# A change to a kernel

A Trainium2 kernel in Tile for eight cores. Each change is traced through the code before it is run; then its result is given, and at the end why.

## The inputs

From the reference program:

~~~python
D_MODEL = 1024
BATCH = 1
SEQ = 512
DEPTH = 1
CTX_LEN = 256
GRID_W = 64
GLA_HEADS = 4
GLA_KEY = D_MODEL // 2
GLA_VAL = D_MODEL
GLA_DK = GLA_KEY // GLA_HEADS
GLA_DV = GLA_VAL // GLA_HEADS
GLA_RANK = 16
GLA_CHUNK = 64
GLA_GATE_NORM = 16.0
CONV_D = D_MODEL
CONV_K = 31
SGU_D = D_MODEL
SGU_GROUPS = 8
SGU_GC = SGU_D // SGU_GROUPS
SGU_CHUNK = 128
N_BRANCH = 3
D_FF = ((8 * D_MODEL + 3 * 256 - 1) // (3 * 256)) * 256
IN_SPLITS = (GLA_KEY, GLA_KEY, GLA_VAL, 2 * GLA_RANK, GLA_VAL, 2 * CONV_D, 2 * SGU_D, N_BRANCH * D_MODEL)
IN_COLS = sum(IN_SPLITS)
EPS = 1e-6
kernel_name = 'hybrid_gla_conv_sgu_dit_block'
_first_inputs = setup_float32
_narrow_inputs = setup_float32
~~~

## The kernel

This version passes the check below.

~~~python
import numpy as np
import ml_dtypes
from concourse import mybir
import concourse.bass as bass
BF = mybir.dt.bfloat16
F32 = mybir.dt.float32
A = mybir.AluOpType
ACT = mybir.ActivationFunctionType
AX = mybir.AxisListType
EPS = 1e-6
C8 = ("core_a", "core_b", "hbm")
C4 = ("core_a", "core_b")
D = 1024
T = 512
TC = 256
FM = (128, 128, 96)
def input_shard_spec():
    return {
        "conv_w": (None, None, C8),
        "conv_b": (None, C8),
        "sgu_ln_g": (None, C8),
        "sgu_ln_b": (None, C8),
        "gla_norm_g": (None, C8),
        "sgu_b": (None, C8, None),
        "sgu_ws": (None, C8, None, None),
        "gla_a_b": (None, None, C4),
        "gla_a_up": (None, None, None, C4),
    }
def _consts():
    i = np.arange(128)
    dirs = np.stack([i % 32 < 16, i % 32 > 15], axis=1)
    ident = np.eye(128)
    same = (i[:, None] // 64) == (i[None, :] // 64)
    mf = same & (i[:, None] <= i[None, :])
    mb = same & (i[:, None] > i[None, :])
    scan = np.ones((128, T))
    scan[:, ::64] = 0.0
    i32 = np.tile(np.eye(32), (4, 1))
    i64 = np.tile(np.eye(64), (2, 1))
    return np.concatenate([ident, dirs, mf, mb, scan, i32, 0.5 * i32, i64], axis=1).astype(ml_dtypes.bfloat16)
def _fold():
    i = np.arange(128)
    return (i[:, None] % 64 == i[None, :] % 64).astype(np.float32)
def kernel(tc, ins, outs):
    nc = tc.nc
    from contextlib import ExitStack
    with ExitStack() as es:
        sb = es.enter_context(tc.sbuf_pool(name="sb", bufs=1))
        wk = es.enter_context(tc.sbuf_pool(name="wk", bufs=2))
        w2 = es.enter_context(tc.sbuf_pool(name="w2", bufs=7))
        pp = es.enter_context(tc.psum_pool(name="pp", bufs=8))
        _body(tc, nc, ins, outs, sb, wk, w2, pp, es)
from contextlib import ExitStack
def _body(tc, nc, ins, outs, sb, wk, w2, pp, es):
    V, S, P = nc.vector, nc.scalar, nc.tensor
    out = outs[0]
    ins = {k: v[:] for k, v in ins.items()}
    def psum(shape, dt=F32):
        return pp.tile(shape, dt, tag="b", name="ps")
    x6 = es.enter_context(tc.sbuf_pool(name="x6", bufs=3))
    xp = [x6.tile([128, 2, D], BF, name="x6t") for t in range(3)]
    sp_order = [nc.sync.dma_start(out=xp[0][:], in_=ins["x"][0][0:256].rearrange("(t p) d -> p t d", p=128))]
    pid = nc.sync.partition_id()
    GA1 = sb.tile([128, 8, 4], F32, name="GA1")
    GA2 = sb.tile([128, 8, 4], F32, name="GA2")
    gS = sb.tile([128, 8, 8], F32, name="gS")
    cR = sb.tile([128, 8, 64], BF, name="cR")
    bR = sb.tile([128, 8, 64], BF, name="bR")
    oR = sb.tile([128, 8, 64], BF, name="oR")
    rR = sb.tile([128, 8, 64], BF, name="rR")
    GG = sb.tile([128, 8, 3, 64], BF, name="GG")
    gR = [GG[:].rearrange("p r b f -> p (r b) f")[:, 8 * i : 8 * i + 8, :] for i in range(3)]
    hR = [sb.tile([FM[j], 8, 64], BF, name="hR%d" % j) for j in range(3)]
    f4 = es.enter_context(tc.sbuf_pool(name="f4", bufs=4))
    e2 = es.enter_context(tc.sbuf_pool(name="e2", bufs=11))
    e1 = es.enter_context(tc.sbuf_pool(name="e1", bufs=8))
    w16 = es.enter_context(tc.sbuf_pool(name="w16", bufs=4))
    es1 = es.enter_context(ExitStack())
    state = {}
    def open_cc(stack, bufs):
        state["cc"] = stack.enter_context(
            tc.collective(replica_groups=[list(range(8))], shared_outs=[t if isinstance(t, bass.AP) else t[:] for t in bufs], sems=len(bufs))
        )
        state["sems"] = list(state["cc"].sems)
    open_cc(es1, [GA1, GA2, gS, cR, bR, oR, rR] + [GG[:, :, b, :] for b in range(3)])
    def a2a(dst, src):
        cc = state["cc"]
        s = state["sems"].pop(0)
        inc = cc.remote_dma_broadcast_einops(
            dst[:], src[:].rearrange("p (s f) -> p s f", s=8), remote_sem=s, rearrange="R p S f -> S p R f"
        )
        cc.wait_inc(s, inc, acquire=[dst[:]])
        return G.add(cc.last_trigger)
    def bcast(dst, src, pat):
        cc = state["cc"]
        s = state["sems"].pop(0)
        inc = cc.remote_dma_broadcast_einops(dst, src, remote_sem=s, repeat=pat)
        cc.wait_inc(s, inc, acquire=[dst])
        return G.add(cc.last_trigger)
    PH = {}
    class Chain:
        last = None
        def __getattr__(self, nm):
            f = getattr(nc.gpsimd, nm)
            def g(*a, **k):
                return self.add(f(*a, **k))
            return g
        def add(self, i):
            if self.last is not None:
                nosync(i.ins, self.last.ins)
            self.last = i
            return i
    G = Chain()
    def nosync(a, b):
        tc.add_manual_dep(
            a, b.name, mybir.DependencyInfo(mybir.DependencyClass.NoSync, mybir.DependencyReason.DATA), reason="act table"
        )
    def phase(n, name, after):
        p = S.preload_act_table_set(name)
        PH[n] = (p, [])
        for m in after:
            for i in PH[m][1]:
                nosync(p.ins, i.ins)
            nosync(p.ins, PH[m][0].ins)
    def act(n, *a, **k):
        i = S.activation(*a, **k)
        nosync(i.ins, PH[n][0].ins)
        PH[n][1].append(i)
        return i
    def spdma(**k):
        d = nc.sync.dma_start(**k)
        if sp_order:
            nosync(d.ins, sp_order[-1].ins)
        sp_order.append(d)
        return d
    w_in = ins["w_in"][0]
    w_ada = ins["w_ada"][0]
    def wslice(src, off, n, name):
        t = w2.tile([128, 8, n], BF, name="w2k") if n <= 128 else (x6 if n == 352 else sb).tile([128, 8, n], BF, name="x6t" if n == 352 else name)
        spdma(out=t[:], in_=src[:, bass.ds(off, n)].rearrange("(k p) c -> p k c", p=128))
        return t
    phase(0, "exp_and_others", [])
    cst = nc.inline_tensor(_consts(), name="cst")
    idt = sb.tile([128, 130], BF, name="idt")
    CR = sb.tile([16, 128], BF, name="CR")
    nc.scalar.dma_start(out=CR[0:8, :], in_=ins["c"].rearrange("o (k p) -> (o k) p", p=128))
    nc.scalar.dma_start(out=CR[8:16, :], in_=ins["c_ctx"].rearrange("(k p) -> k p", p=128))
    nc.scalar.dma_start(out=idt[:], in_=cst[:, 0:130])
    NCST = 256 + T + 128
    CST = sb.tile([128, NCST], BF, name="CST")
    ident = idt[:, 0:128]
    i64 = CST[:, 320 + T : 384 + T]
    maskf = CST[:, 0:128]
    maskb = CST[:, 128:256]
    scanm = CST[:, 256 : 256 + T]
    i32 = CST[:, 256 + T : 288 + T]
    i32h = CST[:, 288 + T : 320 + T]
    E1 = sb.tile([58, 128], BF, name="E1")
    xb = [xp[t // 2][:, t % 2, :] for t in range(6)]
    def xload(i, src):
        return spdma(out=xp[i][:], in_=src.rearrange("(t p) d -> p t d", p=128))
    nc.scalar.dma_start(out=xp[1][:], in_=ins["x"][0][256:512].rearrange("(t p) d -> p t d", p=128))
    nc.scalar.dma_start(out=E1[0:8, :], in_=ins["norm1_g"].rearrange("o (k p) -> (o k) p", p=128))
    nc.scalar.dma_start(out=E1[8:56, :], in_=ins["b_ada"][0].rearrange("(k p) -> k p", p=128))
    nc.scalar.dma_start(out=E1[56:58, :], in_=ins["gla_a_b"][0])
    wA1 = f4.tile([128, 8, 256], BF, name="f4t")
    spdma(out=wA1[:], in_=w_ada[:, bass.ds(pid * 256, 256)].rearrange("(k p) c -> p k c", p=128))
    aup = sb.tile([128, 2, 128], BF, name="aup")
    aupc = sb.tile([128, 128], BF, name="aupc")
    for j in range(4):
        nc.gpsimd.dma_start(out=aupc[32 * j : 32 * j + 32, :], in_=ins["gla_a_up"][0].rearrange("d q c -> (d q) c"))
    NR = 31 + 3 + 16
    VR = sb.tile([NR, 128], BF, name="VR")
    r0 = 0
    rows = {}
    def vrow(name, src, n):
        nonlocal r0
        rows[name] = r0
        G.dma_start(out=VR[r0 : r0 + n, :], in_=src)
        r0 += n
    q_off = (pid // 2) * 128
    wa = sb.tile([128, 8, 32], BF, name="wa")
    wa_dma = spdma(out=wa[:], in_=w_in[:, 2048:2080].rearrange("(k p) c -> p k c", p=128))
    wq = wslice(w_in, q_off, 128, "wq")
    xload(2, ins["ctx"][0])
    spdma(out=CST[:], in_=cst[:, 130:])
    wkk = wslice(w_in, q_off + 512, 128, "wkk")
    wv = wslice(w_in, pid * 128 + 1024, 128, "wv")
    wc2 = wslice(w_in, pid * 128 + 4128, 128, "wc2")
    wc1 = wslice(w_in, pid * 128 + 3104, 128, "wc1")
    wr = wslice(w_in, pid * 128 + 2080, 128, "wr")
    wsv = wslice(w_in, pid * 128 + 6176, 128, "wsv")
    wsr = sb.tile([128, 128], BF, name="wsr")
    spdma(out=wsr[:], in_=ins["sgu_ws"][0, 0])
    srow = sb.tile([1, 256], BF, name="srow")
    spdma(out=srow[:, 0:128], in_=ins["sgu_ln_b"])
    spdma(out=srow[:, 128:256], in_=ins["sgu_b"][0])
    wsu = wslice(w_in, pid * 128 + 5152, 128, "wsu")
    wgt = wslice(w_in, pid * 384 + 7200, 384, "wgt")
    wg = [wgt[:, :, b * 128 : b * 128 + 128] for b in range(3)]
    hTt = [sb.tile([128, 2, T], BF, name="hTt%d" % i) for i in range(4)]
    hct = [e2.tile([128, 4, TC], BF, name="e2t") for i in range(2)]
    def hT(k, sl=slice(0, T)):
        return hTt[k // 2][:, k % 2, sl]
    def hc(k, sl=slice(0, TC)):
        return hct[k // 4][:, k % 4, sl]
    win = []
    NWIN = [2]
    def paced(**k):
        d = spdma(**k)
        win.append(d)
        if len(win) > NWIN[0]:
            tc.add_manual_dep(
                d.ins,
                win[-1 - NWIN[0]].ins.name,
                mybir.DependencyInfo(mybir.DependencyClass.Sync, mybir.DependencyReason.DATA),
                reason="room for the exchanges between the loads",
            )
        return d
    def big(src):
        t = w16.tile([128, 8, D], BF, name="w16t")
        v = src.rearrange("(k p) c -> p k c", p=128)
        for i in range(4):
            paced(out=t[:, 2 * i : 2 * i + 2, :], in_=v[:, 2 * i : 2 * i + 2, :])
        return t
    xown = sb.tile([128, T], BF, name="xown")
    fgb = sb.tile([128, T], BF, name="fgb")
    for i in range(2):
        spdma(out=xown[64 * i : 64 * i + 64, :], in_=ins["x"][0][bass.ds(pid * 64, 64), i * T : i * T + T])
        spdma(out=fgb[64 * i : 64 * i + 64, :], in_=ins["final_g"][i * T : i * T + T].unsqueeze(0).to_broadcast([64, T]))
    fold_d = nc.inline_tensor(_fold(), name="fold_d")
    fold = sb.tile([128, 128], F32, name="fold")
    spdma(out=fold[:], in_=fold_d[:])
    wo = [big(ins["w_o_sgu"][0])]
    wA2 = w2.tile([128, 4, 256], BF, name="w2k"), w2.tile([128, 4, 256], BF, name="w2k")
    wA2b = w2.tile([128, 4, 256], BF, name="w2k"), w2.tile([128, 4, 256], BF, name="w2k")
    wA2 = (wA2, wA2b)
    for j in range(2):
        for i in range(2):
            spdma(
                out=wA2[j][i][:],
                in_=w_ada[i * 512 : i * 512 + 512, bass.ds(pid * 512 + 2048 + j * 256, 256)].rearrange(
                    "(k p) c -> p k c", p=128
                ),
            )
    wo += [big(ins["w_o_conv"][0])]
    wo += [big(ins["w_o_gla"][0])]
    wout = big(ins["w_out"][0])
    NWIN[0] = 3
    wfg = x6.tile([128, 8, 352], BF, name="x6t")
    wfu = x6.tile([128, 8, 352], BF, name="x6t")
    for w_, off in ((wfg, 0), (wfu, 2816)):
        for i in range(2):
            paced(
                out=w_[:, 4 * i : 4 * i + 4, :],
                in_=ins["w_ffn_in"][0][512 * i : 512 * i + 512, bass.ds(pid * 352 + off, 352)].rearrange(
                    "(k p) c -> p k c", p=128
                ),
            )
    v2w = sb.tile([128, T], BF, name="v2w")
    V.memset(v2w[:], 0.0)
    ones_b = sb.tile([128, 128], BF, name="ones_b")
    V.memset(ones_b[:], 1.0)
    ones_c = sb.tile([128, 1], BF, name="ones_c")
    V.memset(ones_c[:], 1.0)
    moments = sb.tile([128, 2], BF, name="moments")
    V.memset(moments[:, 0:1], -1.0 / D)
    V.memset(moments[:, 1:2], 1.0 / D)
    mhalf = sb.tile([128, 4], F32, name="mhalf")
    V.memset(mhalf[:], -0.5)
    epst = sb.tile([128, 1], F32, name="epst")
    V.memset(epst[:], EPS)
    def rsqrt(dst, src, mul=1.0 / D):
        G.tensor_scalar(dst, src, mul, EPS, A.mult, A.add)
        return G.tensor_tensor(dst, dst, mhalf[0 : dst.shape[0], 0 : dst.shape[1]], A.pow)
    def spread(vals, n):
        dg = wk.tile([64, n, 64], BF, name="dg")
        V.tensor_tensor(
            dg[:], ident[0:64, 0:64].unsqueeze(1).to_broadcast([64, n, 64]), vals.unsqueeze(2).to_broadcast([64, n, 64]), A.mult
        )
        ps = psum([128, n, 64])
        P.matmul(
            ps[:].rearrange("p a b -> p (a b)"), ones_b[0:64, :], dg[:].rearrange("p a b -> p (a b)"), start=True, stop=True
        )
        return ps
    ones_r = sb.tile([1, 128], BF, name="ones_r")
    V.memset(ones_r[:], 1.0)
    hcp = sb.tile([128, 8, 94], BF, name="hcp")
    V.memset(hcp[:], 0.0)
    a_sb = sb.tile([128, T + TC], BF, name="a_sb")
    v2 = e2.tile([128, 4, 2, 128], BF, name="e2t")
    V.memset(v2[:], 0.0)
    wps = psum([128, T])
    for i in range(9):
        P.matmul(wps[:], ones_b[:], v2w[:], start=True, stop=True)
    ce = sb.tile([16, 128], F32, name="ce")
    act(0, ce[:], CR[:], ACT.Tanh, scale=0.5)
    CS = sb.tile([16, 128], BF, name="CS")
    V.scalar_tensor_tensor(CS[:], ce[:], 1.0, CR[:], A.add, A.mult)
    ps = psum([128, 16], BF)
    P.transpose(ps[:], CS[:], ident[0:16, 0:16])
    CT = sb.tile([128, 2, 8], BF, name="CT")
    ctc = V.tensor_scalar_mul(CT[:].rearrange("p a b -> p (a b)"), ps[:], 0.5)
    pa = psum([128, 2, 2])
    for i in range(2):
        for k in range(8):
            pal = P.matmul(pa[:, i, :], wA1[:, k, i * 128 : i * 128 + 128], CT[:, :, k], start=(k == 0), stop=(k == 7))
    sA1 = sb.tile([128, 4], F32, name="sA1")
    sA1c = V.tensor_copy(sA1[:], pa[:].rearrange("p a b -> p (a b)"))
    bcast(GA1[:], sA1[:], "R p f -> S p R f")
    tc.add_manual_dep(
        wa_dma.ins,
        sA1c.ins.name,
        mybir.DependencyInfo(mybir.DependencyClass.Sync, mybir.DependencyReason.DATA),
        reason="loads behind the first exchange",
    )
    def vt(nm, n=1, o=0):
        return VT[:, rows[nm] + o : rows[nm] + o + n]
    VT = sb.tile([128, NR], F32, name="VT")
    for i in range(11):
        i_ = P.matmul(wps[:], ones_b[:], v2w[:], start=True, stop=True)
        if i == 0:
            nosync(i_.ins, pal.ins)
    ss = sb.tile([128, 6], F32, name="ss")
    rs = sb.tile([128, 6], F32, name="rs")
    a1 = sb.tile([128, 8, 2], F32, name="a1")
    sh1 = sb.tile([128, 8, 2], F32, name="sh1")
    ET = sb.tile([128, 58], F32, name="ET")
    def mod1():
        ps = psum([128, 58], BF)
        P.transpose(ps[:], E1[:], ident[0:58, 0:58])
        etc_ = V.tensor_copy(ET[:], ps[:])
        nosync(etc_.ins, state["scl0"].ins)
        return etc_
    def mod2():
        gav = GA1[:].rearrange("p r (i x) -> p (r i) x", i=2)
        i_ = V.tensor_tensor(sh1[:], gav[:, 0:8, :], ET[:, 8:16].unsqueeze(2).to_broadcast([128, 8, 2]), A.add)
        nosync(i_.ins, state["scl1"].ins)
        V.scalar_tensor_tensor(
            a1[:], gav[:, 8:16, :], 1.0, ET[:, 16:24].unsqueeze(2).to_broadcast([128, 8, 2]), A.add, A.add
        )
        a1i = V.tensor_tensor(a1[:], a1[:], ET[:, 0:8].unsqueeze(2).to_broadcast([128, 8, 2]), A.mult)
        return a1i
    def normal(i):
        for t in (2 * i, 2 * i + 1):
            junk = hTt[t % 4][:].rearrange("p a b -> p (a b)")
            if t % 2 == 0:
                sqa = S.activation(junk, xb[t], ACT.Square, accum_out=ss[:, t : t + 1])
            else:
                sq = V.scalar_tensor_tensor(junk, xb[t], 1.0, xb[t], A.mult, A.mult, accum_out=ss[:, t : t + 1])
                nosync(sq.ins, (ctc if i == 0 else sA1c).ins)
        rsqrt(rs[:, 2 * i : 2 * i + 2], ss[:, 2 * i : 2 * i + 2])
        for t in (2 * i, 2 * i + 1):
            scl = V.tensor_scalar(xb[t], xb[t], rs[:, t : t + 1], None, A.mult)
            if t == 2:
                nosync(scl.ins, mod1().ins)
        state["scl%d" % i] = scl
        return sqa, scl
    normal(0)
    sqa, scl = normal(1)
    a1i = mod2()
    vrow("conv_w", ins["conv_w"][0], 31)
    for nm in ("conv_b", "sgu_ln_g", "gla_norm_g"):
        vrow(nm, ins[nm], 1)
    cnb = f4.tile([128, 2, D], BF, name="f4t")
    DGc = cnb[:, 0, :].rearrange("p (a b) -> p a b", b=128)
    gbr = cnb[0:2, 1, :]
    G.dma_start(out=gbr[0:1, :], in_=ins["conv_ln_g"])
    G.dma_start(out=gbr[1:2, :], in_=ins["conv_ln_b"])
    for nm in ("norm2_g", "conv_ln_g"):
        vrow(nm, ins[nm].rearrange("o (k p) -> (o k) p", p=128), 8)
    pT = [psum([128, 2, T], BF) for kk in range(3)]
    pT3 = [psum([128, T], BF) for j in range(2)]
    def pt_(k):
        return pT[k // 2][:, k % 2, :] if k < 6 else pT3[k - 6][:]
    for th_ in range(2):
        for k in range(8):
            for t in (2 * th_, 2 * th_ + 1):
                P.transpose(pt_(k)[:, t * 128 : t * 128 + 128], xb[t][:, k * 128 : k * 128 + 128], ident)
    for k in range(8):
        if k in (0, 1, 6):
            hact = S.activation(hT(k), pt_(k), ACT.Identity, bias=sh1[:, k, 0:1], scale=a1[:, k, 0:1])
        else:
            hlast = V.tensor_scalar(hT(k), pt_(k), a1[:, k, 0:1], sh1[:, k, 0:1], A.mult, A.add)
    def proj(w, m=128, src=None, n=T, at=8, hook=None, after=None):
        src = hT if src is None else src
        ps = psum([m, n])
        last = after
        for k in range(8):
            if k == at:
                last = hook()
            i_ = P.matmul(ps[:], w[:, k, 0:m], src(k), start=(k == 0), stop=(k == 7))
            if last is not None:
                nosync(i_.ins, last.ins)
                last = None
        state["pe"] = i_
        return ps
    phase(1, "softplus_and_others", [0])
    nosync(PH[1][0].ins, sqa.ins)
    LG = f4.tile([128, 2, T], F32, name="f4t")
    nab = sb.tile([128, 2], F32, name="nab")
    i_ = V.tensor_scalar_mul(nab[:], ET[:, 56:58], -1.0)
    nosync(i_.ins, a1i.ins)
    G.tensor_tensor(
        aup[:], aupc[:].unsqueeze(1).to_broadcast([128, 2, 128]), idt[:, 128:130].unsqueeze(2).to_broadcast([128, 2, 128]), A.mult
    )
    def proj_a(src, n):
        ps = psum([128, n])
        for k in range(8):
            c_ = 32 * (k % 4)
            i_ = P.matmul(
                ps[c_ : c_ + 32, :], wa[:, k, :], src(k), start=(k < 4), stop=(k > 3), tile_position=(0, c_),
                skip_group_check=True,
            )
            if k == 0:
                nosync(i_.ins, state["pe"].ins)
        state["pe"] = i_
        return ps
    pq = proj(wq)
    pa_ = proj_a(hT, T)
    asc = V.tensor_copy(a_sb[:, 0:T], pa_[:])
    def decay():
        for d in range(2):
            z = psum([128, T])
            i_ = P.matmul(z[:], aup[:, d, :], a_sb[:, 0:T], start=True, stop=True)
            act(1, LG[:, d, :], z[:], ACT.Softplus, scale=-1.0, bias=nab[:, d : d + 1])
        return i_
    pk = proj(wkk, at=4, hook=decay, after=state["pe"])
    junk = hct[0][:].rearrange("p a b -> p (a b)")
    i_ = S.activation(junk, xb[4], ACT.Square, accum_out=ss[:, 4:5])
    nosync(i_.ins, hact.ins)
    junk = hct[1][:].rearrange("p a b -> p (a b)")
    i_ = V.scalar_tensor_tensor(junk, xb[5], 1.0, xb[5], A.mult, A.mult, accum_out=ss[:, 5:6])
    nosync(i_.ins, hlast.ins)
    nosync(asc.ins, i_.ins)
    rsqrt(rs[:, 4:6], ss[:, 4:6])
    for t in (4, 5):
        i_ = V.tensor_scalar(xb[t], xb[t], rs[:, t : t + 1], None, A.mult)
        nosync(i_.ins, hlast.ins)
    for kk in range(2):
        ps = psum([128, 4, TC], BF)
        for j in range(4):
            for t in range(2):
                k = kk * 4 + j
                P.transpose(ps[:, j, t * 128 : t * 128 + 128], xb[4 + t][:, k * 128 : k * 128 + 128], ident)
        for j in range(4):
            k = kk * 4 + j
            if kk == 0:
                S.activation(hc(k), ps[:, j, :], ACT.Identity, bias=sh1[:, k, 1:2], scale=a1[:, k, 1:2])
            else:
                V.tensor_scalar(hc(k), ps[:, j, :], a1[:, k, 1:2], sh1[:, k, 1:2], A.mult, A.add)
    pv = psum([128, 4, 128])
    for t in range(4):
        for k in range(8):
            pvl = P.matmul(pv[:, t, :], hT(k, slice(t * 128, t * 128 + 128)), wv[:, k, :], start=(k == 0), stop=(k == 7))
    vt_ = e1.tile([128, 4, 128], BF, name="e1t")
    S.copy(vt_[:], pv[:])
    G.tensor_copy(v2[0:64, :, 0, :], vt_[0:64, :, :])
    G.tensor_copy(v2[64:128, :, 1, :], vt_[64:128, :, :])
    CL = e2.tile([128, 2, TC], F32, name="e2t")
    state["pe"] = pvl
    pca = proj_a(hc, TC)
    V.tensor_copy(a_sb[:, T : T + TC], pca[:])
    def decay_ctx():
        z = psum([128, 2, TC])
        for d in range(2):
            i_ = P.matmul(z[:, d, :], aup[:, d, :], a_sb[:, T : T + TC], start=True, stop=True)
        for d in range(2):
            act(1, CL[:, d, :], z[:, d, :], ACT.Softplus, scale=-1.0, bias=nab[:, d : d + 1])
        return i_
    pc2 = proj(wc2, at=3, hook=decay_ctx, after=state["pe"])
    phase(2, "exp_and_others", [1])
    ps = psum([128, NR], BF)
    P.transpose(ps[:], VR[:], ident[0:NR, 0:NR])
    V.tensor_copy(VT[:], ps[:])
    DG = sb.tile([128, 31, 32], BF, name="DG")
    G.tensor_tensor(
        DG[:],
        i32h.unsqueeze(1).to_broadcast([128, 31, 32]),
        vt("conv_w", 31).unsqueeze(2).to_broadcast([128, 31, 32]),
        A.mult,
    )
    th = wk.tile([128, T], BF, name="th")
    act(2, th[:], pc2[:], ACT.Tanh, scale=0.5)
    pc1 = proj(wc1)
    V.scalar_tensor_tensor(
        hcp[:, :, 15:79],
        th[:].rearrange("p (r w) -> p r w", w=64),
        1.0,
        pc1[:].rearrange("p (r w) -> p r w", w=64),
        A.add,
        A.mult,
    )
    BC = f4.tile([128, 2, T], F32, name="f4t")
    V.tensor_tensor_scan(BC[:, 0, :], scanm, LG[:, 0, :], 0.0, A.mult, A.add)
    V.tensor_tensor_scan(BC[:, 1, ::-1], scanm, LG[:, 1, ::-1], 0.0, A.mult, A.add)
    EB = f4.tile([128, 2, T], F32, name="f4t")
    EN = LG
    QE = e2.tile([128, 2, T], BF, name="e2t")
    KE = e2.tile([128, 2, T], BF, name="e2t")
    for d in range(2):
        act(2, EN[:, d, :], BC[:, d, :], ACT.Exp, scale=1.0 / 16)
        V.tensor_tensor(KE[:, d, :], pk[:], EN[:, d, :], A.mult)
    for d in range(2):
        act(2, EB[:, d, :], BC[:, d, :], ACT.Exp, scale=-1.0 / 16)
        V.scalar_tensor_tensor(QE[:, d, :], pq[:], 128.0**-0.5, EB[:, d, :], A.mult, A.mult)
    KD = e2.tile([128, 2, T], BF, name="e2t")
    for d in range(2):
        G.tensor_tensor(
            KD[:, d, :].rearrange("p (n c) -> p n c", c=64),
            KE[:, d, :].rearrange("p (n c) -> p n c", c=64),
            EB[:, d, :].rearrange("p (n c) -> p n c", c=64)[:, :, 63 if d == 0 else 0].unsqueeze(2).to_broadcast([128, 8, 64]),
            A.mult,
        )
    G.tensor_tensor(
        DGc,
        ident.unsqueeze(1).to_broadcast([128, 8, 128]),
        vt("conv_ln_g", 8).unsqueeze(2).to_broadcast([128, 8, 128]),
        A.mult,
    )
    CB = e2.tile([128, 2, TC], F32, name="e2t")
    onest = sb.tile([128, TC], BF, name="onest")
    V.memset(onest[:], 1.0)
    for d in range(2):
        V.tensor_tensor_scan(CB[:, d, :], onest[:], CL[:, d, :], 0.0, A.mult, A.add)
    V.tensor_tensor(CB[:, 1, :], CB[:, 1, :], CL[:, 1, :], A.subtract)
    cbt = sb.tile([128, 1], F32, name="cbt")
    V.tensor_scalar_mul(cbt[:], CB[:, 0, TC - 1 : TC], -1.0 / 16)
    CW = CL
    act(2, CW[:, 0, :], CB[:, 0, :], ACT.Exp, scale=1.0 / 16, bias=cbt[:])
    act(2, CW[:, 1, :], CB[:, 1, :], ACT.Exp, scale=-1.0 / 16)
    pck = proj(wkk, 128, hc, TC)
    KC = e1.tile([128, 2, TC], BF, name="e1t")
    for d in range(2):
        V.tensor_tensor(KC[:, d, :], pck[:], CW[:, d, :], A.mult)
    pcv = psum([128, 2, 128])
    for t in range(2):
        for k in range(8):
            P.matmul(pcv[:, t, :], hc(k, slice(t * 128, t * 128 + 128)), wv[:, k, :], start=(k == 0), stop=(k == 7))
    vc = sb.tile([128, 2, 128], BF, name="vc")
    S.copy(vc[:], pcv[:])
    phase(3, "gelu_apprx_tanh_and_others", [2])
    psv = psum([128, 4, 128])
    for t in range(4):
        for k in range(8):
            P.matmul(psv[:, t, :], hT(k, slice(t * 128, t * 128 + 128)), wsv[:, k, :], start=(k == 0), stop=(k == 7))
    stS = sb.tile([128, 8], F32, name="stS")
    sv = e1.tile([128, 4, 128], BF, name="e1t")
    jk = sb.tile([128, 128], BF, name="jk")
    for t in range(4):
        act(3, sv[:, t, :], psv[:, t, :], ACT.Gelu_apprx_tanh, accum_out=stS[:, t : t + 1])
        V.scalar_tensor_tensor(jk[:], sv[:, t, :], 1.0, sv[:, t, :], A.mult, A.mult, accum_out=stS[:, 4 + t : 5 + t])
    bcast(gS[:], stS[:], "R p f -> S p R f")
    hg = sb.tile([128, 1], F32, name="hg")
    V.tensor_scalar_mul(hg[:], vt("gla_norm_g"), 0.5)
    pr = proj(wr)
    thr = wk.tile([128, T], BF, name="th")
    act(3, thr[:], pr[:], ACT.Tanh, scale=0.5)
    prg = sb.tile([128, T], BF, name="prg")
    V.tensor_scalar(prg[:], pr[:], hg[:], None, A.mult)
    sr = sb.tile([128, T], BF, name="sr")
    V.scalar_tensor_tensor(sr[:], thr[:], 1.0, prg[:], A.add, A.mult)
    a2a(rR, sr)
    ps = psum([128, 4, 128], BF)
    for d in range(2):
        for t in range(2):
            P.transpose(ps[:, d * 2 + t, :], KC[:, d, t * 128 : t * 128 + 128], ident)
    KCT = e1.tile([128, 4, 128], BF, name="e1t")
    V.tensor_copy(KCT[:], ps[:])
    ps = psum([128, 128], BF)
    P.transpose(ps[:], wsr[:], ident)
    wsT = sb.tile([128, 128], BF, name="wsT")
    V.tensor_copy(wsT[:], ps[:])
    ps = psum([128, 8, 128], BF)
    for d in range(2):
        for t in range(4):
            P.transpose(ps[:, d * 4 + t, :], KD[:, d, t * 128 : t * 128 + 128], ident)
    KT = e2.tile([128, 8, 128], BF, name="e2t")
    V.tensor_copy(KT[:], ps[:])
    pS0 = psum([128, 2, 128])
    for d in range(2):
        for t in range(2):
            P.matmul(pS0[:, d, :], KCT[:, d * 2 + t, :], vc[:, t, :], start=(t == 0), stop=(t == 1))
    SBt = [e2.tile([128, 8, 128], BF, name="e2t") for d in range(2)]
    for d in range(2):
        S.copy(SBt[d][:, 0 if d == 0 else 7, :], pS0[:, d, :])
    pcg = [psum([128, T]) for g in range(4)]
    for i in range(31):
        j = i % 4
        for g in range(4):
            rows_ = slice(32 * g, 32 * g + 32)
            P.matmul(
                pcg[g][32 * j : 32 * j + 32, :].rearrange("p (r w) -> p r w", w=64),
                DG[rows_, i, :],
                hcp[rows_, :, i : i + 64],
                start=(i < 4),
                stop=(i > 26),
                tile_position=(32 * g, 32 * j),
                skip_group_check=True,
            )
    cvs = x6.tile([128, 4, T], BF, name="x6t")
    for g in range(4):
        cvl = S.copy(cvs[:, g, :], pcg[g][:])
    ps = psum([1, 128])
    P.matmul(ps[:], ones_c[:], wsT[:], start=True, stop=True)
    rsum = sb.tile([1, 128], BF, name="rsum")
    V.tensor_copy(rsum[:], ps[:])
    AM = []
    for d in range(2):
        pA = psum([128, 4, 128])
        for t in range(4):
            sl = slice(t * 128, t * 128 + 128)
            P.matmul(pA[:, t, :], KE[:, d, sl], QE[:, d, sl], start=True, stop=True)
        am = e1.tile([128, 4, 128], BF, name="e1t")
        m = maskf if d == 0 else maskb
        V.tensor_tensor(am[:], pA[:], m.unsqueeze(1).to_broadcast([128, 4, 128]), A.mult)
        AM.append(am)
    ps = psum([128, 128])
    P.matmul(ps[:], srow[:, 0:128], rsum[:], start=True, stop=False)
    P.matmul(ps[:], ones_r[:], srow[:, 128:256], start=False, stop=True)
    TB = sb.tile([128, 128], F32, name="TB")
    V.tensor_copy(TB[:], ps[:])
    for i in (2,):
        pg = proj(wg[i])
        t = sb.tile([128, T], BF, name="gt%d" % i)
        gi = act(3, t[:], pg[:], ACT.Tanh, scale=0.5)
        if i == 2:
            nosync(gi.ins, cvl.ins)
        a2a(GG[:, :, i, :], t)
    pcv_ = psum([128, T])
    for g in range(4):
        P.matmul(
            pcv_[32 * g : 32 * g + 32, :], i32, cvs[:, g, :], start=True, stop=True, tile_position=(0, 32 * g),
            skip_group_check=True,
        )
    yc = sb.tile([128, T], BF, name="yc")
    S.activation(yc[:], pcv_[:], ACT.Identity, bias=vt("conv_b"))
    a2a(bR, yc)
    for half in range(2):
        for d in range(2):
            tp = half if d == 0 else 1 - half
            pU = psum([128, 2, 2, 128])
            for t2 in range(2):
                t = tp * 2 + t2
                P.matmul(
                    pU[:, t2, :, :], KT[:, d * 4 + t, :], v2[:, t, :, :], start=True, stop=True
                )
            order = range(4) if d == 0 else range(3, -1, -1)
            for j in order:
                n = tp * 4 + j
                last = 7 if d == 0 else 0
                if n == last:
                    continue
                col = n * 64 + (63 if d == 0 else 0)
                V.scalar_tensor_tensor(
                    SBt[d][:, n + 1 if d == 0 else n - 1, :], SBt[d][:, n, :], EB[:, d, col : col + 1],
                    pU[:, j // 2, j % 2, :], A.mult, A.add,
                )
    sst = sb.tile([128, 8], F32, name="sst")
    V.tensor_reduce(sst[:], gS[:].rearrange("p r n -> p n r"), AX.X, A.add)
    V.tensor_scalar_mul(sst[:], sst[:], 1.0 / D)
    svar = sb.tile([128, 4], F32, name="svar")
    V.tensor_tensor(svar[:], sst[:, 0:4], sst[:, 0:4], A.mult)
    V.tensor_tensor(svar[:], sst[:, 4:8], svar[:], A.subtract)
    rsqrt(svar[:], svar[:], 1.0)
    psu = proj(wsu)
    su = sb.tile([128, T], BF, name="su")
    act(3, su[:], psu[:], ACT.Gelu_apprx_tanh)
    pa2 = psum([128, 4])
    for n in range(4):
        for k in range(8):
            P.matmul(
                pa2[:, n : n + 1],
                wA2[n // 2][k // 4][:, k % 4, (n % 2) * 128 : (n % 2) * 128 + 128],
                CT[:, 0, k : k + 1],
                start=(k == 0),
                stop=(k == 7),
            )
    ad2 = sb.tile([128, 4], F32, name="ad2")
    V.tensor_copy(ad2[:], pa2[:])
    bcast(GA2[:], ad2[:], "R p f -> S p R f")
    for i in (1,):
        pg = proj(wg[i])
        t = sb.tile([128, T], BF, name="gt%d" % i)
        gi = act(3, t[:], pg[:], ACT.Tanh, scale=0.5)
        if i == 2:
            nosync(gi.ins, cvl.ins)
        a2a(GG[:, :, i, :], t)
    bsq = wk.tile([128, 8, 64], BF, name="bsq")
    bs_ = V.tensor_tensor(bsq[:], bR[:], bR[:], A.mult)
    svn = e1.tile([128, 4, 128], BF, name="e1t")
    for t in range(4):
        V.tensor_scalar(svn[:, t, :], sv[:, t, :], sst[:, t : t + 1], svar[:, t : t + 1], A.subtract, A.mult)
    psp = psum([128, 4, 128])
    for t in range(4):
        P.matmul(psp[:, t, :], svn[:, t, :], wsT[:], start=True, stop=True)
    sp = e1.tile([128, 4, 128], BF, name="e1t")
    i_ = V.scalar_tensor_tensor(
        sp[:], psp[:], vt("sgu_ln_g"), TB[:].unsqueeze(1).to_broadcast([128, 4, 128]), A.mult, A.add
    )
    nosync(i_.ins, bs_.ins)
    oC = sb.tile([128, T], BF, name="oC")
    V.tensor_tensor(oC[:], sp[:].rearrange("p a b -> p (a b)"), su[:], A.mult)
    a2a(cR, oC)
    pst = psum([64, 3])
    for k in range(8):
        P.matmul(pst[:, 0:2], bR[:, k, :], moments[:], start=(k == 0), stop=(k == 7))
    for k in range(8):
        P.matmul(pst[:, 2:3], bsq[:, k, :], moments[:, 1:2], start=(k == 0), stop=(k == 7))
    cs = sb.tile([64, 3], F32, name="cs")
    V.tensor_copy(cs[:], pst[:])
    cvar = sb.tile([64, 1], F32, name="cvar")
    V.scalar_tensor_tensor(cvar[:], cs[:, 0:1], cs[:, 1:2], cs[:, 2:3], A.mult, A.add)
    rsqrt(cvar[:], cvar[:], 1.0)
    mrs = sb.tile([64, 2], BF, name="mrs")
    V.memset(mrs[:, 1:2], 1.0)
    V.tensor_tensor(mrs[:, 0:1], cs[:, 0:1], cvar[:], A.mult)
    po = psum([128, T])
    for t in range(4):
        for d in range(2):
            P.matmul(
                po[:, t * 128 : t * 128 + 128], vt_[:, t, :], AM[d][:, t, :], start=(t == 0 and d == 0), stop=False,
                skip_group_check=True,
            )
    for i in range(8):
        for d in range(2):
            n = i if d == 0 else 7 - i
            P.matmul(
                po[:, n * 64 : n * 64 + 64], SBt[d][:, n, :], QE[:, d, n * 64 : n * 64 + 64], start=False,
                stop=(i == 7 and d == 1), skip_group_check=True,
            )
    oraw = sb.tile([128, T], BF, name="oraw")
    S.copy(oraw[:], po[:])
    a2a(oR, oraw)
    for i in (0,):
        pg = psum([128, T])
        for k in range(8):
            if k == 4:
                pc = spread(cvar[:], 1)
                prow = psum([2, 64])
                P.matmul(prow[:], mrs[:], ident[0:64, 0:64], start=True, stop=True)
            P.matmul(pg[:], wg[i][:, k, :], hT(k), start=(k == 0), stop=(k == 7))
        t = sb.tile([128, T], BF, name="gt%d" % i)
        gi = act(3, t[:], pg[:], ACT.Tanh, scale=0.5)
        if i == 2:
            nosync(gi.ins, cvl.ins)
        a2a(GG[:, :, i, :], t)
    phase(4, "silu_and_others", [3])
    row = sb.tile([2, 64], BF, name="row")
    V.tensor_copy(row[:], prow[:])
    yn = e1.tile([128, 8, 64], BF, name="e1t")
    V.tensor_tensor(yn[:], bR[:], pc[:, 0:1, :].to_broadcast([128, 8, 64]), A.mult)
    osq = wk.tile([128, 8, 64], BF, name="bsq")
    V.tensor_tensor(osq[:], oR[:], oR[:], A.mult)
    og = e1.tile([128, 8, 64], BF, name="e1t")
    og_ = V.tensor_tensor(og[:], oR[:], rR[:], A.mult)
    sec = sb.tile([128, 32], F32, name="sec")
    V.tensor_tensor(sec[:], GA2[:].rearrange("p r f -> p (r f)"), ET[:, 24:56], A.add)
    a2 = sb.tile([128, 8], F32, name="a2")
    V.scalar_tensor_tensor(a2[:], sec[:, 16:24], 1.0, vt("norm2_g", 8), A.add, A.mult)
    V.tensor_scalar_mul(sec[:, 0:8], sec[:, 0:8], 0.5)
    wfo = []
    wfo_v = ins["w_ffn_out"][0].rearrange("(r f) c -> f r c", f=352)
    def load_wfo(j, after=None, t=None, pieces=range(4), m=2):
        if t is None:
            t = w16.tile([128, 8, D], BF, name="w16t")
            wfo.append(t)
        for i in pieces:
            d = paced(
                out=t[0 : FM[j], m * i : m * i + m, :], in_=wfo_v[128 * j : 128 * j + FM[j], m * i : m * i + m, :]
            )
            if after is not None and i == pieces[0]:
                tc.add_manual_dep(
                    d.ins,
                    after.ins.name,
                    mybir.DependencyInfo(mybir.DependencyClass.Sync, mybir.DependencyReason.DATA),
                    reason="loads behind the exchange",
                )
    load_wfo(0, pieces=range(5), m=1)
    def branch(w, src, between={}):
        py = psum([128, 8, 64])
        last = None
        for m in range(8):
            if m in between:
                last = between[m]()
            for k in range(8):
                i_ = P.matmul(py[:, m, :], w[:, k, m * 128 : m * 128 + 128], src[:, k, :], start=(k == 0), stop=(k == 7))
                if last is not None:
                    nosync(i_.ins, last.ins)
                    last = None
        return py
    oB = e1.tile([128, 8, 64], BF, name="e1t")
    ors = sb.tile([64, 4], F32, name="ors")
    def conv_norm():
        pn = psum([128, 8, 64])
        for k in range(8):
            P.matmul(
                pn[:, k, :], gbr[:, k * 128 : k * 128 + 128], row[:], start=(k == 0), stop=False, skip_group_check=True
            )
        for k in range(8):
            last = P.matmul(pn[:, k, :], DGc[:, k, :], yn[:, k, :], start=False, stop=(k == 7), skip_group_check=True)
        act(4, oB[:], pn[:], ACT.Silu)
        return last
    def gla_norm():
        pst = psum([64, 4])
        for n in range(4):
            for k in range(2):
                P.matmul(pst[:, n : n + 1], osq[:, 2 * n + k, :], ones_c[:], start=(k == 0), stop=(k == 1))
        state["ors"] = V.tensor_scalar(ors[:], pst[:], 1.0 / 256, EPS, A.mult, A.add)
        G.tensor_tensor(ors[:], ors[:], mhalf[0:64, :], A.pow)
    def norms():
        gla_norm()
        return conv_norm()
    py = branch(wo[0], cR, {5: norms})
    yacc = e2.tile([128, 8, 64], F32, name="e2t")
    i_ = V.scalar_tensor_tensor(yacc[:], gR[2][:], 1.0, py[:], A.add, A.mult)
    nosync(i_.ins, state["ors"].ins)
    es1.close()
    PIECES = ((0, 1), (1, 1), (2, 2), (4, 4))
    gh01 = [f4.tile([128, 8, 4 * 64], BF, name="f4t") for i in range(2)]
    ghv = gh01[0][:].rearrange("p r f -> p (r f)")
    gh = [ghv[:, k0 * 512 : (k0 + nk) * 512].rearrange("p (r f) -> p r f", r=8) for k0, nk in PIECES[:3]] + [gh01[1][:]]
    go = [f4.tile([128, 8, 256], BF, name="f4t") for i in range(2)]
    open_cc(es, gh + hR + go)
    gb = []
    dgs = []
    for n, o in (("g1b", 0), ("g2b", 24)):
        dg = e2.tile([128, 8, 128], BF, name="e2t")
        G.tensor_tensor(
            dg[:],
            ident.unsqueeze(1).to_broadcast([128, 8, 128]),
            sec[:, o : o + 8].unsqueeze(2).to_broadcast([128, 8, 128]),
            A.mult,
        )
        dgs.append(dg)
    oA = e1.tile([128, 8, 64], BF, name="e1t")
    def gla_scale():
        prs = spread(ors[:], 4)
        state["oA"] = V.tensor_tensor(
            oA[:].rearrange("p (a b) c -> p a b c", b=2),
            og[:].rearrange("p (a b) c -> p a b c", b=2),
            prs[:].unsqueeze(2).to_broadcast([128, 4, 2, 64]),
            A.mult,
        )
    py = branch(wo[1], oB, {2: gla_scale})
    yt = e2.tile([128, 8, 64], F32, name="e2t")
    V.scalar_tensor_tensor(yt[:], gR[1][:], 1.0, py[:], A.add, A.mult)
    prev = V.tensor_tensor(yacc[:], yacc[:], yt[:], A.add)
    yb = e1.tile([128, 8, 64], BF, name="e1t")
    for i in range(2):
        sl = slice(4 * i, 4 * i + 4)
        py = psum([128, 4, 64])
        for m in range(4):
            for k in range(8):
                c0 = (4 * i + m) * 128
                P.matmul(py[:, m, :], wo[2][:, k, c0 : c0 + 128], oA[:, k, :], start=(k == 0), stop=(k == 7))
        y2 = wk.tile([128, 4, 64], F32, name="y2")
        i_ = V.scalar_tensor_tensor(y2[:], gR[0][:, sl, :], 1.0, py[:], A.add, A.mult)
        nosync(i_.ins, prev.ins)
        prev = V.tensor_tensor(yb[:, sl, :], y2[:], yacc[:, sl, :], A.add)
    def folded(src, nm):
        ps = psum([128, 1])
        P.matmul(ps[:], fold[:], src, start=True, stop=True)
        r = sb.tile([128, 1], F32, name="fr" + nm)
        V.tensor_scalar(r[:], ps[:], 1.0 / D, EPS, A.mult, A.add)
        G.tensor_tensor(r[:], r[:], mhalf[:, 0:1], A.pow)
        return r
    PARTS = ((0, 192), (192, 192), (384, 128))
    rts = sb.tile([128, T], F32, name="rts")
    jns = yc
    def residual(pz, g, base, name):
        h = e2.tile([128, T], F32, name="e2t")
        q_ = sb.tile([128, 4], F32, name=name + "q")
        for i, (c0, n) in enumerate(PARTS):
            sl = slice(c0, c0 + n)
            t = rts[:, sl]
            i_ = V.tensor_tensor(t, pz[i][:], g[:, sl], A.mult)
            if i > 0:
                nosync(i_.ins, prev.ins)
            prev = V.tensor_tensor(h[:, sl], t, base[:, sl], A.add)
            jn = jns[:, sl]
            S.activation(jn, h[:, sl], ACT.Square, accum_out=q_[:, i : i + 1])
        V.tensor_reduce(q_[:, 3:4], q_[:, 0:3], AX.X, A.add)
        return h, folded(q_[:, 3:4], name)
    def rowmat(dg):
        ps = psum([128, T])
        for i in range(2):
            P.matmul(
                ps[64 * i : 64 * i + 64, :],
                ones_b[:, 0:64],
                dg[:, 4 * i : 4 * i + 4, :].rearrange("p a b -> p (a b)"),
                start=True,
                stop=True,
                skip_group_check=True,
            )
        t = e2.tile([128, T], F32, name="e2t")
        S.copy(t[:], ps[:])
        gb.append(t)
    rowmat(dgs[0])
    wps = psum([128, T])
    def keep_warm(n):
        for i in range(n):
            P.matmul(wps[:], ones_b[:], v2w[:], start=True, stop=True)
    pz = [psum([128, n]) for c0, n in PARTS]
    for n, (o, nc_) in enumerate(PARTS):
        for k in range(8):
            for i in range(2):
                c0 = i * T + o
                P.matmul(
                    pz[n][64 * i : 64 * i + 64, :], yb[:, k, :], wout[:, k, c0 : c0 + nc_], start=(k == 0), stop=(k == 7),
                    skip_group_check=True,
                )
    keep_warm(2)
    h1, r1 = residual(pz, gb[0], xown, "h1")
    keep_warm(4)
    hn = e1.tile([128, T], BF, name="e1t")
    V.tensor_copy(hn[:], h1[:])
    dgr = sb.tile([128, 64], BF, name="dgr")
    V.tensor_scalar(dgr[:], i64, r1[:], None, A.mult)
    for pc_, (k0, nk) in enumerate(PIECES):
        pt = psum([128, nk, 64])
        hm = sb.tile([128, nk, 64], BF, name="hm%d" % pc_)
        for kk in range(nk):
            hf, kc = (k0 + kk) // 4, (k0 + kk) % 4
            pr_ = slice(64 * hf, 64 * hf + 64)
            P.matmul(pt[:, kk, :], hn[pr_, kc * 128 : kc * 128 + 128], dgr[pr_, :], start=True, stop=True)
        for kk in range(nk):
            k = k0 + kk
            if k in (1, 3, 7):
                S.activation(hm[:, kk, :], pt[:, kk, :], ACT.Identity, bias=sec[:, 8 + k : 9 + k], scale=a2[:, k : k + 1])
            else:
                hml = V.tensor_scalar(hm[:, kk, :], pt[:, kk, :], a2[:, k : k + 1], sec[:, 8 + k : 9 + k], A.mult, A.add)
        bcast(gh[pc_], hm[:].rearrange("p a b -> p (a b)"), "R p f -> S p R f")
    rowmat(dgs[1])
    keep_warm(8)
    load_wfo(0, hml, wfo[0], range(5, 8), 1)
    load_wfo(1)
    load_wfo(2)
    pgu = [[psum([FM[j], 8, 64]) for w_ in range(2)] for j in range(3)]
    for pc_, (k0, nk) in enumerate(PIECES):
        for j in range(3):
            for wi, w_ in enumerate((wfg, wfu)):
                for kk in range(nk):
                    k = k0 + kk
                    P.matmul(
                        pgu[j][wi][:],
                        w_[:, k, j * 128 : j * 128 + FM[j]],
                        gh[pc_].rearrange("p r (k t) -> p r k t", k=nk)[:, :, kk, :],
                        start=(k == 0),
                        stop=(k == 7),
                    )
    for j in range(3):
        sg = wk.tile([128, T], F32, name="sg")
        act(4, sg[0 : FM[j], :], pgu[j][0][:].rearrange("p a b -> p (a b)"), ACT.Silu)
        hid = e1.tile([FM[j], T], BF, name="e1t")
        V.tensor_tensor(hid[:], pgu[j][1][:].rearrange("p a b -> p (a b)"), sg[0 : FM[j], :], A.mult)
        a2a(hR[j], hid)
    pf = [psum([128, n]) for c0, n in PARTS]
    for js in ((0, 1), (2,)):
        for n, (o, nc_) in enumerate(PARTS):
            for j in js:
                for r in range(8):
                    for i in range(2):
                        c0 = i * T + o
                        P.matmul(
                            pf[n][64 * i : 64 * i + 64, :],
                            hR[j][:, r, :],
                            wfo[j][0 : FM[j], r, c0 : c0 + nc_],
                            start=(j == 0 and r == 0),
                            stop=(j == 2 and r == 7),
                            skip_group_check=True,
                        )
    h2, r2 = residual(pf, gb[1], h1, "h2")
    ov = out[0].rearrange("(r t) (h i c) -> i h t r c", t=64, h=2, i=2)
    V.tensor_tensor(h2[:], h2[:], fgb[:], A.mult)
    for i in range(2):
        so = sb.tile([128, 256], BF, name="so%d" % i)
        sl = slice(256 * i, 256 * i + 256)
        if i == 0:
            V.tensor_scalar(so[:], h2[:, sl], r2[:], None, A.mult)
        else:
            S.activation(so[:], h2[:, sl], ACT.Copy, scale=r2[:])
        bcast(go[i][:], so[:], "R p f -> S p R f")
    for i in range(2):
        for hf in range(2):
            nc.sync.dma_start(out=ov[i, hf], in_=go[i][64 * hf : 64 * hf + 64, :, :])
~~~

## The check

Each version is built for the chip and then run in the instruction-level simulator with its race detector on. The run must end, and the outputs must be finite and agree with the reference within bounds. A version can fail by a data race, a semaphore race, a deadlock, NaN or inf, wrong values, a read of memory that it has not written, or a refusal by the build. The simulator fills memory that was never written with NaN and refuses most reads of bytes that still belong to an earlier tile. Tile gives a tile its slot at its first write; tiles of one tag take their slots in the order in which the code first writes them, while other ready work may be reordered; a deadlock over slots is found when the kernel is built. The race detector takes semaphore waits and drains, with what follows from them, as order. Queue order serves between TensorE's matmuls and transposes, except in the row-tile case below; on another engine it does not order a compute instruction's write after an earlier compute instruction's read, whatever the distance. It also counts as data races, when nothing orders them, two engines on one PSUM bank and 32-partition quadrant, reads included; two matmuls from different row tiles of one tiling mode into one bank and quadrant; and two Pool instructions in which different Q7 cores both read or both write the same 16 partitions, the cores being counted from each operand's start partition. A wait on an engine's compute instruction covers its earlier compute instructions. Most reads of SBUF or PSUM bytes last written under another tensor's name are refused, padding included.

## Change 1, to the kernel above

~~~diff
--- before.py
+++ after.py
@@ -776,7 +776,7 @@
                     mybir.DependencyInfo(mybir.DependencyClass.Sync, mybir.DependencyReason.DATA),
                     reason="loads behind the exchange",
                 )
-    load_wfo(0, pieces=range(5), m=1)
+    load_wfo(0, pieces=range(2), m=1)
     def branch(w, src, between={}):
         py = psum([128, 8, 64])
         last = None
@@ -816,12 +816,11 @@
     i_ = V.scalar_tensor_tensor(yacc[:], gR[2][:], 1.0, py[:], A.add, A.mult)
     nosync(i_.ins, state["ors"].ins)
     es1.close()
-    PIECES = ((0, 1), (1, 1), (2, 2), (4, 4))
-    gh01 = [f4.tile([128, 8, 4 * 64], BF, name="f4t") for i in range(2)]
-    ghv = gh01[0][:].rearrange("p r f -> p (r f)")
-    gh = [ghv[:, k0 * 512 : (k0 + nk) * 512].rearrange("p (r f) -> p r f", r=8) for k0, nk in PIECES[:3]] + [gh01[1][:]]
+    gh01 = [f4.tile([128, 2, 8, 128], BF, name="f4t") for i in range(2)]
+    gh = [gh01[p // 2][:, p % 2, :, :] for p in range(4)]
+    RB = e1.tile([128, 8, 64], BF, name="e1t")
     go = [f4.tile([128, 8, 256], BF, name="f4t") for i in range(2)]
-    open_cc(es, gh + hR + go)
+    open_cc(es, gh + [RB] + hR + go)
     gb = []
     dgs = []
     for n, o in (("g1b", 0), ("g2b", 24)):
@@ -897,63 +896,86 @@
         S.copy(t[:], ps[:])
         gb.append(t)
     rowmat(dgs[0])
-    wps = psum([128, T])
-    def keep_warm(n):
-        for i in range(n):
-            P.matmul(wps[:], ones_b[:], v2w[:], start=True, stop=True)
-    pz = [psum([128, n]) for c0, n in PARTS]
-    for n, (o, nc_) in enumerate(PARTS):
+    h1 = e2.tile([128, T], F32, name="e2t")
+    hb = e1.tile([128, T], BF, name="e1t")
+    q1 = sb.tile([128, 5], F32, name="q1")
+    a2v = a2[:].rearrange("p (h c) -> p c h", h=2)
+    pz = [psum([128, 128]) for p in range(4)]
+    prev = None
+    for p in range(4):
+        sl = slice(128 * p, 128 * p + 128)
         for k in range(8):
             for i in range(2):
-                c0 = i * T + o
+                c0 = i * T + p * 128
                 P.matmul(
-                    pz[n][64 * i : 64 * i + 64, :], yb[:, k, :], wout[:, k, c0 : c0 + nc_], start=(k == 0), stop=(k == 7),
+                    pz[p][64 * i : 64 * i + 64, :], yb[:, k, :], wout[:, k, c0 : c0 + 128], start=(k == 0), stop=(k == 7),
                     skip_group_check=True,
                 )
-    keep_warm(2)
-    h1, r1 = residual(pz, gb[0], xown, "h1")
-    keep_warm(4)
-    hn = e1.tile([128, T], BF, name="e1t")
-    V.tensor_copy(hn[:], h1[:])
-    dgr = sb.tile([128, 64], BF, name="dgr")
-    V.tensor_scalar(dgr[:], i64, r1[:], None, A.mult)
-    for pc_, (k0, nk) in enumerate(PIECES):
-        pt = psum([128, nk, 64])
-        hm = sb.tile([128, nk, 64], BF, name="hm%d" % pc_)
-        for kk in range(nk):
-            hf, kc = (k0 + kk) // 4, (k0 + kk) % 4
+        i_ = V.tensor_tensor(rts[:, sl], pz[p][:], gb[0][:, sl], A.mult)
+        if prev is not None:
+            nosync(i_.ins, prev.ins)
+        hbl = V.tensor_tensor(hb[:, sl], rts[:, sl], xown[:, sl], A.add)
+        G.tensor_tensor(h1[:, sl], rts[:, sl], xown[:, sl], A.add)
+        pt = psum([128, 2, 64], BF)
+        for hf in range(2):
             pr_ = slice(64 * hf, 64 * hf + 64)
-            P.matmul(pt[:, kk, :], hn[pr_, kc * 128 : kc * 128 + 128], dgr[pr_, :], start=True, stop=True)
-        for kk in range(nk):
-            k = k0 + kk
-            if k in (1, 3, 7):
-                S.activation(hm[:, kk, :], pt[:, kk, :], ACT.Identity, bias=sec[:, 8 + k : 9 + k], scale=a2[:, k : k + 1])
-            else:
-                hml = V.tensor_scalar(hm[:, kk, :], pt[:, kk, :], a2[:, k : k + 1], sec[:, 8 + k : 9 + k], A.mult, A.add)
-        bcast(gh[pc_], hm[:].rearrange("p a b -> p (a b)"), "R p f -> S p R f")
-    rowmat(dgs[1])
-    keep_warm(8)
-    load_wfo(0, hml, wfo[0], range(5, 8), 1)
+            P.transpose(pt[:, hf, :], hb[pr_, sl], ident[pr_, pr_])
+        hm = sb.tile([128, 2, 64], BF, name="hm%d" % p)
+        prev = V.tensor_tensor(hm[:], pt[:], a2v[:, p, :].unsqueeze(2).to_broadcast([128, 2, 64]), A.mult)
+        bcast(gh[p], hm[:].rearrange("p a b -> p (a b)"), "R p f -> S p R f")
+        S.activation(jns[:, sl], h1[:, sl], ACT.Square, accum_out=q1[:, p : p + 1])
+        if p == 1:
+            hml = prev
+    load_wfo(0, hml, wfo[0], range(2, 8), 1)
+    V.tensor_reduce(q1[:, 4:5], q1[:, 0:4], AX.X, A.add)
+    r1 = folded(q1[:, 4:5], "h1")
+    prb = spread(r1[0:64, :], 1)
+    rb = sb.tile([128, 64], BF, name="rb")
+    S.copy(rb[:], prb[:].rearrange("p a b -> p (a b)"))
+    bcast(RB[:], rb[:], "R p f -> S p R f")
+    sh2 = sb.tile([128, 8], BF, name="sh2")
+    V.tensor_copy(sh2[:], sec[:, 8:16])
+    pbs = psum([128, 6])
+    for j in range(3):
+        for wi, w_ in enumerate((wfg, wfu)):
+            for k in range(8):
+                P.matmul(
+                    pbs[0 : FM[j], 2 * j + wi : 2 * j + wi + 1], w_[:, k, j * 128 : j * 128 + FM[j]], sh2[:, k : k + 1],
+                    start=(k == 0), stop=(k == 7),
+                )
+    bgu = sb.tile([128, 6], F32, name="bgu")
+    V.memset(bgu[:], 0.0)
+    for j in range(3):
+        V.tensor_copy(bgu[0 : FM[j], 2 * j : 2 * j + 2], pbs[0 : FM[j], 2 * j : 2 * j + 2])
     load_wfo(1)
     load_wfo(2)
     pgu = [[psum([FM[j], 8, 64]) for w_ in range(2)] for j in range(3)]
-    for pc_, (k0, nk) in enumerate(PIECES):
+    for i in range(4):
+        P.matmul(pgu[0][0][:].rearrange("p a b -> p (a b)"), ones_b[:], v2w[:], start=True, stop=True)
+    for ps_ in ((0,), (1,), (2, 3)):
         for j in range(3):
             for wi, w_ in enumerate((wfg, wfu)):
-                for kk in range(nk):
-                    k = k0 + kk
-                    P.matmul(
-                        pgu[j][wi][:],
-                        w_[:, k, j * 128 : j * 128 + FM[j]],
-                        gh[pc_].rearrange("p r (k t) -> p r k t", k=nk)[:, :, kk, :],
-                        start=(k == 0),
-                        stop=(k == 7),
-                    )
+                for p in ps_:
+                    for hf in range(2):
+                        k = 4 * hf + p
+                        P.matmul(
+                            pgu[j][wi][:],
+                            w_[:, k, j * 128 : j * 128 + FM[j]],
+                            gh[p][:, :, 64 * hf : 64 * hf + 64],
+                            start=(p == 0 and hf == 0),
+                            stop=(p == 3 and hf == 1),
+                        )
+    rowmat(dgs[1])
+    RBf = RB[:].rearrange("p a b -> p (a b)")
     for j in range(3):
-        sg = wk.tile([128, T], F32, name="sg")
-        act(4, sg[0 : FM[j], :], pgu[j][0][:].rearrange("p a b -> p (a b)"), ACT.Silu)
-        hid = e1.tile([FM[j], T], BF, name="e1t")
-        V.tensor_tensor(hid[:], pgu[j][1][:].rearrange("p a b -> p (a b)"), sg[0 : FM[j], :], A.mult)
+        f_ = FM[j]
+        tg = e2.tile([128, T], F32, name="e2t")
+        V.tensor_tensor(tg[0:f_, :], pgu[j][0][:].rearrange("p a b -> p (a b)"), RBf[0:f_, :], A.mult)
+        act(4, tg[0:f_, :], tg[0:f_, :], ACT.Silu, bias=bgu[0:f_, 2 * j : 2 * j + 1])
+        tu = e2.tile([128, T], F32, name="e2t")
+        V.tensor_tensor(tu[0:f_, :], pgu[j][1][:].rearrange("p a b -> p (a b)"), RBf[0:f_, :], A.mult)
+        hid = e1.tile([f_, T], BF, name="e1t")
+        V.scalar_tensor_tensor(hid[:], tu[0:f_, :], bgu[0:f_, 2 * j + 1 : 2 * j + 2], tg[0:f_, :], A.add, A.mult)
         a2a(hR[j], hid)
     pf = [psum([128, n]) for c0, n in PARTS]
     for js in ((0, 1), (2,)):
~~~

### Trace

1. The diff, hunk by hunk.
 - Hunk 1: `load_wfo(0, pieces=range(5), m=1)` becomes `range(2)`; the destination is the `w16t` slot of `wfo[0]`.
 - Hunk 2: `gh` becomes four views of two `f4t` tiles. A new `RB` of tag `e1t` joins the collective, so the semaphores go from 9 to 10.
 - Hunk 3a: `w_out` is done in four pieces of 128 columns, each with a `pz[p]` bank, `hb`, `h1`, a `pt` bank with two transposes, `hm` and a broadcast.
 - Hunk 3b: `r1` is sent separately through `spread`, `rb` and `RB`. The shift becomes a bias through `sh2`, `pbs` and `bgu`.
 - Hunk 3c: the ffn matmuls read `gh[p]`. The epilogue uses `tg` and `tu` of tag `e2t`. `rowmat(dgs[1])` moves, and `keep_warm` goes.

2. Hunk 1. Are all pieces of `wfo[0]` loaded? `range(2)` with m=1 loads r = 0 and 1. `load_wfo(0, hml, wfo[0], range(2, 8), 1)` loads 2 to 7, six rows, and each of the eight is written once. The first late load waits on `hml`, the `hm` multiply of p == 1, which needs nothing from `wfo`. No cycle follows.

3. Hunk 2, semaphores. `gh + [RB] + hR + go` is 4+1+3+2 = 10. The pops are four `bcast(gh[p])`, `bcast(RB[:])`, three `a2a(hR[j])` and two `go`, which is 10 in the same order as the list. The first collective also used 10, and `es1.close()` comes before this one opens.

4. Hunk 2, slots. A `gh01` tile is 2·8·128·2 = 4096 bytes, equal to the old 8·256·2. `RB` is 8·64·2 = 1024 bytes, the `e1t` size. Could `RB` starve the eight `e1` slots? From `yn` on, the tiles are `yn, og, oB, RB, oA, yb, hb`, seven, and the eight older ones (`vt_` to `sp`) have their last readers before the norm code. The `hid` tiles then reuse slots of `yn` or `og`, whose readers are done. No wait closes on itself.

5. Hunk 3a, layout. `h1` holds column 512·hf + c at partition 64·hf + t. For p = 0 the slice is columns 0 to 127 and 512 to 639, so k = 0 and 4; for p = 3 it is k = 3 and 7. `a2v[:, p, h]` is `a2[:, 4h + p]`, which matches `k = 4 * hf + p` in the ffn loop. `hm` flattens to hf·64 + t, and the reader takes `gh[p][:, :, 64 * hf : 64 * hf + 64]`, shape [128, 8, 64] in order (R, t). The values agree.

6. Hunk 3b, algebra. The old value was a2·h·r + shift; the new one is r·(W·(a2·h)) + W·shift. `RB[:, R, t]` is the r of token 64R + t on every partition, since `spread` multiplies ones by a diagonal of `r1[0:64, :]`. `sec[:, 8:16]` is the second shift. Both algebra and indices hold.

7. `pbs` and `bgu`. Each column group runs k = 0 to 7 to its end before the next `start`, so the clearing of bits by a later group leaves finished data alone. For j = 2 only partitions 0 to 95 are copied, the ones written. `bgu` is memset first. All reads are of written bytes.

8. PSUM slots. `pgu` takes six, `rowmat(dgs[1])` a seventh, and `pbs` is freed by its three copies. `pf[0]` to `pf[2]` come after the epilogue frees the `pgu` banks. Eight slots suffice. The four warming matmuls into `pgu[0][0]` write 0 and are followed by a `start=True` group, so nothing remains of them.

9. The `e2` pool. `h1`, `gb[0]`, `gb[1]`, six `tg`/`tu` tiles and `h2` are needed against 11 slots, with `yacc`, `yt` and `dgs` released. It closes without a count at the limit.

10. The matmuls into `pz[p]`. i = 0 and i = 1 write partitions 0 to 63 and 64 to 127 with K = 128 each, so they differ in column tile and quadrants, not in row tile. No conflict arises.

11. The transposes:
 `pt = psum([128, 2, 64], BF)`
 `P.transpose(pt[:, hf, :], hb[pr_, sl], ident[pr_, pr_])`
 The dtype of the output equals the input's, and `ident[64:128, 64:128]` is an identity on the same partitions as `hb[64:128]`. So the operands are legal. Which row tiles are used? For hf = 0 the contraction runs over partitions 0 to 63, row tile 0 of height 64. For hf = 1 it runs over 64 to 127, row tile 64 of the same shape. Both outputs span 128 partitions, all four quadrants, of the one bank of `pt`: bytes 0 to 127 and 128 to 255 of each partition.

12. Does anything order the two? Both wait on the same producer, `hbl`, and stand back to back on the TensorE queue. No other engine acts between them, and the second has no dependency on a consumer of the first, for the only reader is the later `V.tensor_tensor(hm[:], pt[:], ...)`. Disjoint columns do not help: the Trainium skill's PSUM page says that different row tiles cannot access one bank at the same time, that software must synchronise them, and that two such writes into one bank and quadrant raise the collision. The check states that queue order does not serve across row tiles of one tiling mode.

13. Did the removed code have this? Its pieces were `((0, 1), (1, 1), (2, 2), (4, 4))`. For pieces 0 to 2, `hf` is 0 throughout; for the last, k = 4 to 7 and `hf` is 1 throughout. Each `pt` thus saw one row tile. The convolution also gives each row group g its own `pcg[g]`. The new loop puts both halves in one bank, for p = 0, 1, 2 and 3 alike.

14. The other additions near it. `G.tensor_tensor(h1[:, sl], ...)` reads SBUF only, as GpSimd must. Its reader `S.activation(jns[:, sl], h1[:, sl], ...)` depends on it through the tile. `act(4, tg...)` works in place with an fp32 per-partition bias.

15. Weighing. Layout, algebra, semaphores, slots and loads close. What stays open is the pair of transposes from row tiles 0 and 64 into one PSUM bank and the same quadrants with no wait between, four times over and on every schedule. No build rule among the printed lines stops it, and the forecast is that the race detector reports a PSUM bank conflict at the first `pt`.

Verdict before the run: it fails with a data race (chance of passing: 6 in 100).

### Result

The version failed with a data race.

~~~text
concourse.bass_interp.WorkerRaceCondition: Worker process crashed during simulation: 1 (exit code 1), 2 (exit code 1), 3 (exit code 1), 4 (exit code 1), 5 (exit code 1), 6 (exit code 1), 7 (exit code 1), 8 (exit code 1)
Worker 1 raised bass_rust.PsumBankConflict: PSUM bank conflict (core 0): PE WRITE(ps_1362) and the earlier PE WRITE(ps_1362) both use PSUM bank 1, partitions 0-31, and nothing orders them: the earlier instruction is PE instruction #1490 and engine PE is only synchronized with PE instructions through #1488. PSUM collision: two Tensor Engine matmuls from different row tiles (stationary operands at SBUF partitions 0 and 64, tiling mode 64x128) write the same PSUM bank quadrant (partitions 0-127 and 0-127) without ordering. The PE array runs different row tiles of one tiling mode concurrently; on  [cut]
Prior Instruction I-1363 :  PE Matmult out=[dt.bfloat16@ps_1362_set:[[128, 128], [1, 64]]] in=[dt.bfloat16@idt_142_set:[[130, 64], [1, 64]], dt.bfloat16@e1t_1337_set:[[512, 64], [1, 128]]] start_tensor_calc=True stop_tensor_calc=True is_transpose=True tile_size=(64, 128) tile_position=(0, 0) ldweights=False  layer=timed_kernel
Current Instruction I-1364 :  PE Matmult out=[dt.bfloat16@ps_1362_set+64:[[128, 128], [1, 64]]] in=[dt.bfloat16@idt_142_set+8384:[[130, 64], [1, 64]], dt.bfloat16@e1t_1337_set+32768:[[512, 64], [1, 128]]] start_tensor_calc=True stop_tensor_calc=True is_transpose=True tile_size=(64, 128) tile_position=(64, 0) ldweights=False  update:S[PE_88]+=2 layer=timed_kernel
Prior Instruction Traceback:
File "kernel.py", line 52, in kernel
_body(tc, nc, ins, outs, sb, wk, w2, pp, es)
File "kernel.py", line 922, in _body
P.transpose(pt[:, hf, :], hb[pr_, sl], ident[pr_, pr_])
~~~

## Trying a fix

Steps 11 and 12 found this fault. The two writes to `ps_1362`, instructions 1363 and 1364, are the transposes into `pt` for `hf` 0 and 1, at row tiles 0 and 64 in mode 64x128. Transposing all 128 partitions of `hb[:, sl]` at once leaves one write and the same layout, 64·hf + t.

~~~diff
--- before.py
+++ after.py
@@ -918,7 +918,5 @@
         G.tensor_tensor(h1[:, sl], rts[:, sl], xown[:, sl], A.add)
         pt = psum([128, 2, 64], BF)
-        for hf in range(2):
-            pr_ = slice(64 * hf, 64 * hf + 64)
-            P.transpose(pt[:, hf, :], hb[pr_, sl], ident[pr_, pr_])
+        P.transpose(pt[:].rearrange("p a b -> p (a b)"), hb[:, sl], ident)
         hm = sb.tile([128, 2, 64], BF, name="hm%d" % p)
         prev = V.tensor_tensor(hm[:], pt[:], a2v[:, p, :].unsqueeze(2).to_broadcast([128, 2, 64]), A.mult)
~~~

Each `pt` gets one full-height transpose, so no second row tile writes its bank. Output column 64·hf + t is partition 64·hf + t of `hb`, hence `hm`, `gh` and the ffn indices stay right. No tile, slot or semaphore is added. The run stopped at this fault, so the `RB` exchange, the `bgu` bias and the in-place Silu have not yet been shown; their ten semaphores, the slots and the algebra count out on paper, which leaves a moderate risk. Chance of passing: 84 in 100.

The patched version passed the check.

The pass confirms that the full-height transpose clears the conflict and keeps the values within bounds; the patched version was not run on a chip. The patch cures the fault: one write per `pt` replaces two, for all four pieces. It adds no wait and keeps the rest of the change, giving up only two half-height transposes side by side. No other place needs mending. `RB`, `bgu` and the in-place Silu passed together, not each alone.

## Why change 1 failed

The deciding rule stands in the check and on the Trainium skill's PSUM page: different row tiles of one tiling mode may not write one bank and quadrant at once, and queue order does not separate them. Before the change, each `pt` was filled from one partition half.

The fault likely holds on a chip too: the skill page reports error 1004 or silently wrong sums for matmuls from two row tiles of one tiling mode into one bank and quadrant. This kernel on a chip is not run.

The trace in hindsight. The forecast of the trace was right. Step 11 found the two row tiles and the one bank, and step 12 decided it by finding no wait between them. Step 4's count of eight older `e1t` tiles stands: `vt_`, `KC`, `sv`, `KCT`, two `am`, `svn` and `sp`. Its sentence on the `hid` tiles is loose: seven tiles leave one of the eight slots over, so the first of the three `hid` tiles need not reuse the slot of `yn` or `og`. Step 13's comparison with `PIECES` holds. The pass of the patched version bears out, in the simulator, that the slots, semaphores, algebra and `pbs` of steps 3 to 9 work together.

To carry over. When transposes or matmuls of one tiling mode take their operands from different partition parts, such as halves, check whether two of them write one PSUM bank and quadrant with nothing but queue order between: they are different row tiles, and TensorE queue order does not separate them.
